# A change to a kernel

A Trainium2 kernel in raw Bass. Each change is traced through the code before it is run; then its result is given, and at the end why.

## The inputs

From the reference program:

~~~python
D_MODEL = 1024
BATCH = 1
SEQ = 256
DEPTH = 1
D_MIX = D_MODEL
C_CONV = D_MIX // 4
C_POOL = D_MIX // 4
C_ATTN = D_MIX - C_CONV - C_POOL
DIFF_HEADS = 4
DIFF_HEAD_DIM = C_ATTN // (2 * DIFF_HEADS)
CONV_WIDTH = 31
POOL_WINDOWS = (2, 4, 8, 16)
POOL_GROUP = C_POOL // len(POOL_WINDOWS)
N_IN = 2 * C_CONV + C_POOL + 3 * C_ATTN
N_EXPERT_GROUPS = 4
EXPERTS_PER_GROUP = 4
N_EXPERTS = N_EXPERT_GROUPS * EXPERTS_PER_GROUP
D_EXPERT = D_MODEL // 4
MOE_TOP_K = 2
ATTN_BLOCK = 128
NORM_EPS = 1e-6
DEPTH_2 = 2
HEAD_DIM = 64
A_Q_HEADS = 8
A_KV_HEADS = 2
WINDOW = 128
B_HEADS = 8
WIN_ROWS = 8
WIN_COLS = 16
QCOLS = 16
KCOLS = QCOLS + WIN_COLS
C_Q_HEADS = 8
C_KV_HEADS = 2
A_Q = A_Q_HEADS * HEAD_DIM
A_KV = A_KV_HEADS * HEAD_DIM
B_W = B_HEADS * HEAD_DIM
C_Q = C_Q_HEADS * HEAD_DIM
C_KV = C_KV_HEADS * HEAD_DIM
BRANCH_WIDTH = A_Q
N_BRANCH = 3
IN_SIZES = (A_Q, A_KV, A_KV, B_W, B_W, B_W, C_Q, C_KV, C_KV, N_BRANCH * D_MODEL)
D_FF = 2816
META = 16
BLOCK = 128
def setup_inputs(seed=0):
    out = dict(first_inputs(seed))
    for name, value in second_inputs(seed + 1).items():
        if name != "x":
            out[name + "_2"] = value
    return out
def setup_inputs(seed=0):
    import zlib
    import numpy as np
    out = dict(_drawn_inputs(seed))
    spreads = {}
    factors = {'conv_b': 3.695,
     'conv_ln_g': 4.726,
     'conv_ln_b': 7.047,
     'conv_pw_b': 3.74,
     'pool_scale': 3.844,
     'q_norm_g': 4.844,
     'k_norm_g': 4.341,
     'router_g_b': 8.0,
     'router_e_b': 8.0,
     'ffn1_norm_2': 6.122,
     'mix_norm_2': 8.0,
     'sink_a_2': 8.0,
     'rpb_b_2': 6.469,
     'qnorm_c_2': 8.0,
     'knorm_c_2': 8.0,
     'ffn2_norm_2': 6.295,
     'final_norm_2': 2.726}
    for name, (base, spread) in spreads.items():
        noise = np.random.default_rng([zlib.crc32(name.encode()), seed]).standard_normal(out[name].shape)
        drawn = base * np.exp(spread * noise) if base else spread * noise
        out[name] = __import__('jax').numpy.asarray(drawn.astype(out[name].dtype))
    for name, factor in factors.items():
        out[name] = (out[name] * factor).astype(out[name].dtype)
    return out
~~~

## The kernel

This version passes the check below. Parts that the changes do not touch are left out, as marked.

~~~python
from contextlib import ExitStack
import numpy as np
import concourse.bass as bass
from concourse import mybir
F32 = mybir.dt.float32
F32R = mybir.dt.float32r
I32 = mybir.dt.int32
ALU = mybir.AluOpType
ACT = mybir.ActivationFunctionType
AX = mybir.AxisListType
P = 128
D = 1024
KD = D // P
SEQ = 256
META = 16
L = SEQ + META
EPS = 1e-6
LAYERS = 2
HD = 64
FF = 2816
FT = FF // P
HEADS1 = 4
MOE_T = 4096 // P
# ... lines 24 to 29 stand in the diff
IN1, OUT1 = 18, 8
MOE_C = 2 * MOE_HALF + MOE_HALF * KD // BLK
# ... lines 32 to 34 left out
QKV_T, GATE_T = 24, 24
BRANCH_C, OUT_C = 3 * 4 * KD // BLK, KD
LAYER_C = 2 * FFN_C + QKV_T + GATE_T + BRANCH_C + OUT_C
CHUNKS = B1_CHUNKS + LAYERS * LAYER_C
# ... lines 39 to 41 left out
OUTS = B1_OUTS + LAYERS * LAYER_O
R_KA, R_KC, R_KB, R_QA, R_QC, R_QB = 0, 1, 2, 6, 10, 14
QKV_ORDER = ([("kA", 0), ("kC", 0)] + [("kB", t) for t in range(4)] + [("v", t) for t in range(6)]
# ... lines 45 to 57 stand in the diff
CASTC_IN_LAYER = 1 + QKV_EVENT_LIST.index(("castC", 0))
IN1_ORDER = ([("q", 0), ("k", 0), ("q", 1), ("k", 1), ("v", 0), ("v", 1), ("a", 0), ("g", 0), ("a", 1), ("g", 1),
              ("q", 2), ("k", 2), ("q", 3), ("k", 3), ("v", 2), ("v", 3), ("p", 0), ("p", 1)])
IN1_AT = {e: c for c, e in enumerate(IN1_ORDER)}
KEYS_A, KEYS_B = (4, 5, 0, 1), (2, 3, 6, 7)
MISC = ["stat", "sum0", "spread0", "spread1", "v0", "conv", "conv_mean", "conv_var", "sum1", "conv_spread",
        "spread2", "spread3", "v1", "pointwise"]
MISC_AT = {e: i for i, e in enumerate(MISC)}
B1_EVENTS = [("router", 0), ("gates_turn", 0)] + [("gates_cast", e) for e in range(8)]
B1E = {e: i for i, e in enumerate(B1_EVENTS)}
B1_AUX = len(B1_EVENTS)
# ... lines 69 to 73 left out
BRANCH_AT = {e: u for u, e in enumerate(BRANCH_ORDER)}
def pair_tiles(p):
    typ, t = p // 4, p % 4
    return typ, t, (R_QA, R_QB, R_QC)[typ] + t, (R_KA, R_KB + t, R_KC)[typ]
def v_column(typ, t, b):
# ... lines 79 to 85 stand in the diff
C_QN1 = C_PS + 2
C_SUB = C_QN1 + 2
C_LAM = C_SUB + 1
C_RB = C_LAM + 4
C_FIRST = C_RB + 20
# ... lines 91 to 98 stand in the diff
NM = M_MA + 3 * L
class Count:
    def __init__(self, start=0):
        self.n, self.term, self.stack = start, 0, []
    def up(self, k=1):
        self.n += k
        return k
# ... lines 106 to 116 left out
def build(nc, stream, xT, cols, mats, b1mats, rpbz, u_rows, out):
    with ExitStack() as ctx:
        def sb(name, shape, dt=F32):
            return ctx.enter_context(nc.sbuf_tensor(name, shape, dt))
        def sem(name):
            return ctx.enter_context(nc.semaphore(name))
# ... lines 123 to 130 left out
        qk = sb("qk", [P, 18, L])
        G = sb("G", [P, GATE_T, L])
# ... lines 133 to 138 left out
        col = sb("col", [P, NC])
        mat = sb("mat", [P, NM])
        small = sb("small", [P, 256])
        router_w = sb("router_w", [P, KD, 20])
        PS = ctx.enter_context(nc.psum_tensor("PS", [P, 8, 512], F32))
# ... lines 144 to 165 left out
        Sm = G[:, 21, :]
# ... lines 167 to 178 left out
        late = mat[:, M_TAB:M_TAB + 7 * L]
# ... lines 180 to 189 left out
        conv_ms, conv_rs = small[:, 184:186], small[:, 186:188]
        qk_gain = small[:, 188:190]
# ... lines 192 to 197 stand in the diff
        chunk_used = sem("chunk_used")
        out_free = sem("out_free")
        aux_out, aux_free = sem("aux_out"), sem("aux_free")
        h_landed = [sem(f"h_landed{i}") for i in range(4)]
        cols_landed, consts_landed = sem("cols_landed"), sem("consts_landed")
        warm_ready, x_squared = sem("warm_ready"), sem("x_squared")
        x_hi_done, x_lo_done = sem("x_hi_done"), sem("x_lo_done")
        squares_summed, rstd_done = sem("squares_summed"), sem("rstd_done")
# ... lines 206 to 211 stand in the diff
            sem("probs_ready"), sem("turned0_out"), sem("turned1_out"), sem("probsT_act"), sem("probsT_dve"))
        m_scores_out, m_logits_ready, m_exp_done, m_rden_ready, m_probs_ready, m_turned_out, m_probsT = (
# ... lines 214 to 222 left out
        half_summed, ones_landed = sem("half_summed"), sem("ones_landed")
# ... lines 224 to 241 left out
        dve_step, act_step, pool_step = sem("dve_step"), sem("act_step"), sem("pool_step")
# ... lines 243 to 275 left out
        def pair_hi(act, l, p):
            act.wait_ge(pv_out, l * PAIRS + p + 1)
            act.activation(a_hi[:, p, 0:SEQ], PS[:, 7, 0:SEQ], ACT.Copy).then_inc(o_hi_done, 1)
        def m_out(a, m):
            return a[:, 4 * m:4 * m + 4, SEQ:L], PS[:, 6, 0:64].rearrange("p (t i) -> p t i", t=4)
        def m_hi(act, l, m):
            act.wait_ge(m_pv_out, l * 3 + m + 1)
            to, of = m_out(a_hi, m)
            act.activation(to, of, ACT.Copy).then_inc(m_hi_done, 1)
        def sig(act, ob, l, k, nt):
            j = BRANCH_ORDER[k][1] * KD + BRANCH_ORDER[k][0]
            act.wait_ge(out_free, ob + (FFN_UP + KD + QKV_T + j + 1))
            act.activation(G[:, j, 0:nt], G[:, j, 0:nt], ACT.Sigmoid).then_inc(gate_sig, 1)
# ... lines 289 to 303 left out
        def _(sp):
            sp.dma_start(h[:, 0:2, :], xT[:, 0:2, :]).then_inc(h_landed[0], 16)
            sp.dma_start(col[:, :], cols).then_inc(cols_landed, 16)
            sp.dma_start(raw[:, 0, :], stream[0]).then_inc(raw_landed[0], 16)
            for i in range(1, 4):
# ... lines 309 to 321 stand in the diff
            sp.dma_start(Gf[:, 2048:4096], b1mats[:, 3328:5376]).then_inc(conv_w_landed, 16)
            sp.dma_start(bB[:, 0:1024], b1mats[:, 2048:3072]).then_inc(pool_consts_landed, 16)
            sp.dma_start(late[:, 1648:1904], b1mats[:, 3072:3328]).then_inc(pool_consts_landed, 16)
            for n in range(3 * RING, IN1 - 2):
                reload(n, n % RING)
            sp.wait_ge(setup_done, 1)
            sp.wait_ge(conv_input, 1)
            sp.dma_start(u_rows[0], U[:, 0, :]).then_inc(u_stored[0], 16)
            reload(IN1 - 2, (IN1 - 2) % RING)
            sp.wait_ge(conv_input, 2)
            sp.dma_start(u_rows[1], U[:, 1, :]).then_inc(u_stored[1], 16)
            for i in range(2):
                sp.wait_ge(u_stored[i], 16)
                for s in range(4):
                    src = bass.AP(u_rows.tensor, i * P * UW_T + s, [[UW_T, 32], [32 * UW_T, 4], [1, TAP_T]])
                    sp.dma_start(U4[i][32 * s:32 * s + 32, :, :], src).then_inc(taps_landed[i], 16)
# ... lines 338 to 340 left out
            sp.wait_ge(chunk_used, IN1 + OUT1 - 1)
            sp.dma_start(late, mats[:, M_TAB:]).then_inc(tables_landed, 16)
            with sp.Fori(8, STREAM // RING) as i:
# ... lines 344 to 347 left out
            for j in range(KD // 2):
                sp.wait_ge(out_ready, j + 1)
                sp.dma_start(out[:, 2 * j:2 * j + 2, :], qk[:, 2 * j:2 * j + 2, 0:SEQ]).then_inc(stored, 16)
            sp.wait_ge(stored, 16 * (KD // 2))
        @block.scalar
        def _(act):
            def split_hi(n, slot):
# ... lines 355 to 361 left out
                act.activation(w_hi[:, slot, :], raw[:, slot, :], ACT.Copy).then_inc(hi_done, 1)
            def norm_hi(v, m, o, n_tok=L):
                act.wait_ge(out_free, o + 1)
                act.activation(x_hi[:, m, 0:n_tok], h[:, m, 0:n_tok], ACT.Copy,
                               scale=col[:, bass.ds(C_G + v * KD + m, 1)]).then_inc(x_hi_done, 1)
            ff = Count()
            def ffn_up(c0, slot0, o, tiles, n_tok, one_split=False):
# ... lines 369 to 372 left out
                def turn(c, o, f, first):
                    for s in range(4):
# ... lines 375 to 380 left out
                        if s % 2 == 1 and not (first and s == 1 and one_split):
                            act.wait_ge(out_free, o + s)
# ... lines 383 to 410 left out
            def head_tile(c):
# ... lines 412 to 414 left out
                act.activation(qk[:, t, 0:SEQ], PS[:, c % 2, 0:SEQ], ACT.Copy).then_inc(qk_raw, 1)
                act.activation(head_sq[:, t % 4, :], PS[:, c % 2, 0:SEQ], ACT.Square).then_inc(in_free[c % 2], 1)
            def values_out(j):
                e = f"v{j}"
                act.wait_ge(misc_out, MISC_AT[e] + 1)
                act.activation(v1[:, :, 2 * j * P:2 * (j + 1) * P], PS[:, misc_bank(e), 0:512].rearrange("p (k c) -> p k c", k=2),
                               ACT.Copy).then_inc(misc_free[misc_bank(e) % 2], 1)
# ... lines 422 to 428 left out
            def probs1_out(hd):
                act.wait_ge(turned1_done, hd + 1)
                for m in range(2):
                    at = 6 * P * (hd % 2) + 3 * P * m
                    act.activation(PT[:, at:at + 3 * P], PS[:, pair_bank(hd, m), 0:3 * P], ACT.Copy).then_inc(probs1_copied, 1)
# ... lines 434 to 444 left out
            def conv_gates(i):
                c = IN1_AT["g", i]
                act.wait_ge(in_free[c % 2], in_bank_uses(c))
                act.activation(qk[:, 12 + i, 0:SEQ], qk[:, 12 + i, 0:SEQ], ACT.Sigmoid).then_inc(conv_gate, 1)
# ... lines 449 to 477 left out
            def h_square(m):
                act.wait_ge(out_free, m + 1)
# ... lines 480 to 540 left out
            act.activation(rstd[:, 0:SEQ], PS[:, 7, 0:SEQ], ACT.Copy).then_inc(rstd_done, 1)
# ... lines 542 to 546 left out
            act.wait_ge(out_free, OUT1 + 1)
            act.activation(S_sb[:, 0, 0, 0:SEQ], S_sb[:, 0, 0, 0:SEQ], ACT.Silu).then_inc(act_done, 1)
            act.wait_ge(aux_out, B1E["gates_turn", 0] + 1)
            act.activation(gates_T, PS[0:48, 5, 0:SEQ], ACT.Copy).then_inc(gates_hi, 1)
            split_hi(IN1 + OUT1 + 5, (IN1 + OUT1 + 5) % RING)
            def gates_out(half):
                for e in range(4 * half, 4 * half + 4):
                    k = B1E["gates_cast", e]
                    act.wait_ge(aux_out, k + 1)
                    act.activation(gates_bc[:, 2 * e:2 * e + 2, :], PS[:, 4 + k % 4, 0:512].rearrange("p (u t) -> p u t", u=2),
                                   ACT.Copy).then_inc(aux_free, 1)
# ... lines 558 to 565 left out
            def final_gain(m):
                act.wait_ge(out_free, OUTS - KD + m + 1)
                if m == KD - 1:
                    act.activation(S_sb[:, 0, 0, 0:SEQ], h[:, m, 0:SEQ], ACT.Square).then_inc(h_squared, 1)
                act.activation(qk[:, m, 0:SEQ], h[:, m, 0:SEQ], ACT.Copy,
                               scale=col[:, C_G + 8 * KD + m:C_G + 8 * KD + m + 1]).then_inc(final_gained, 1)
            for l in range(LAYERS):
                nt, units = tokens(l), meta_units(l)
                cb = l * LAYER_C + B1_CHUNKS
                ob = l * LAYER_O + B1_OUTS
                sl, bk = B2S, 0
# ... lines 577 to 588 stand in the diff
                    i = 4 * (p % 2) + 2 * b + qt
                    tile = S4[:, p % 2, b, qt, 0:L]
                    act.wait_ge(logits_ready, l * 48 + 4 * p + 2 * b + qt + 1)
                    act.activation(tile, tile, ACT.Exp, scale=-1.0, bias=minp[:, i:i + 1],
                                   accum_out=sump[:, i:i + 1]).then_inc(exp_done, nexp.up())
                def turned0(p):
                    act.wait_ge(turned0_out, l * PAIRS + p + 1)
                    act.activation(PT_b[0], PS[:, 6, 0:512], ACT.Copy).then_inc(probsT_act, 1)
                def m_exp(m):
# ... lines 598 to 603 left out
                    if m == 0:
                        act.activation(summ[:, 1:2], minm[:, 0:1], ACT.Exp,
                                       bias=col[:, bass.ds(l * 9 + (C_SINK + 8), 1)]).then_inc(m_exp_done, 1)
                def m_turned(m):
                    act.wait_ge(m_turned_out, l * 3 + m + 1)
                    if m == 1:
                        act.activation(PTm[0:META, 0:192], PS[0:META, 6, 0:192], ACT.Copy).then_inc(m_probsT, 2)
                        return
                    act.activation(PTm, PS[:, 6, 0:256], ACT.Copy).then_inc(m_probsT, 1)
                    act.activation(PTm2[0:META, :], PS[0:META, 6, 256:384], ACT.Copy).then_inc(m_probsT, 1)
# ... lines 614 to 617 left out
                def meta_queries(m):
                    if m == 2:
                        act.wait_ge(roped, l * 10 + 10)
                    act.activation(q_meta[:, m // 2, :].rearrange("p (t i) -> p t i", t=4),
                                   qk[:, (R_QA, None, R_QC)[m]:(R_QA, None, R_QC)[m] + 4, SEQ:L], ACT.Copy).then_inc(q_meta_done, 1)
                act.wait_ge(roped, l * 10 + 5)
                if units:
                    meta_queries(0)
                for s in range(PAIRS + 1):
# ... lines 627 to 643 left out
                    if s < 4:
                        for b in range(2):
                            i = 4 * (s % 2) + 2 * b
                            act.activation(snkp[:, i:i + 2], minp[:, i:i + 2], ACT.Exp,
                                           bias=col[:, bass.ds(l * 9 + (C_SINK + s + 4 * b), 1)]).then_inc(exp_done, nexp.up())
# ... lines 649 to 659 left out
                def mixed_hi(m):
                    act.wait_ge(mixed_ready, l * KD + m + 1)
                    act.activation(a_hi[:, 12 + m, 0:nt], S_sb[:, m % 2, 0, 0:nt], ACT.Copy).then_inc(mix_hi_done, 1)
# ... lines 663 to 682 left out
        def _(pe):
            ax = Count()
            def aux_begin():
                k = ax.n
                if not (isinstance(ax.now, int) and k < 4):
                    pe.wait_ge(aux_free, ax.now - 3)
                return 4 + k % 4
            def aux_end(mm):
                mm.then_inc(aux_out, ax.up())
# ... lines 692 to 703 left out
            def chunk8(n, slot, o, bk, n_tok, xh, xl, ready=None, lag=4, within=None):
                pe.wait_ge(lo_done, n + 1)
                if not isinstance(o, int) or o >= lag:
                    pe.wait_ge(out_free, o - (lag - 1))
# ... lines 708 to 715 left out
            def stat(v):
# ... lines 717 to 732 left out
            def down(cb, slot0, ob, bk0, kt, n_tok, abase, beside=None):
                blk = 0
                for m in range(KD):
                    for k in range(kt):
# ... lines 737 to 739 left out
                        if k == 0:
                            pe.wait_ge(out_free, ob + (m - 3))
# ... lines 742 to 763 left out
            def first_stat():
                pe.wait_ge(ones_landed, 16)
# ... lines 766 to 895 left out
            def beside_in(c):
                if c == 2:
                    first_stat()
                if c == 4:
                    pe.wait_ge(consts_landed, 16)
# ... lines 901 to 970 left out
            def router(k):
                pe.wait_ge(out_free, k + 1)
# ... lines 973 to 1007 left out
            def beside_first_turn(s):
# ... lines 1009 to 1014 left out
                if s == 3:
# ... lines 1016 to 1020 left out
                    pe.wait_ge(aux_free, B1E["gates_turn", 0] + 1)
# ... lines 1022 to 1030 left out
            for half in range(2):
# ... lines 1032 to 1034 left out
                     MOE_HALF, SEQ, ab, beside=None if half else (lambda m: gates_cast(1) if m == 1 else None))
                cb += MOE_C
# ... lines 1037 to 1043 stand in the diff
                ob = l * LAYER_O + B1_OUTS
                sl, bk = B2S, B2B
# ... lines 1046 to 1050 left out
                for t, (kind, i) in enumerate(QKV_ORDER):
                    chunk8(cb + (c + t), (sl + c + t) % RING, ob + (o + t), (bk + o + t) % 4, nt if kind[0] == "q" else L, x_hi, x_lo,
                           (x_lo_done, (l * 3 + 3) * KD) if t == 0 else None)
                    for what, i in QKV_EVENTS.get(t, []):
                        if what == "stat":
# ... lines 1056 to 1070 stand in the diff
                            pe.transpose(PS[:, b, P:2 * P], vs[:, P:2 * P], ident)
                            mm = pe.transpose(PS[0:META, b, 2 * P:3 * P], vs[:, 2 * P:L], ident)
                        elif what == "sumC":
                            pe.wait_ge(c_squared, l * 5 + 5)
                            for e in range(5):
                                mm = pe.matmul(PS[0:10, b, 0:L], mat[:, M_SEL16 + 17 * e:M_SEL16 + 17 * e + 10],
                                               G[:, e, :], start=(e == 0), stop=(e == 4))
                        else:
                            pe.wait_ge(c_rstd, l + 1)
                            for u in range(2):
                                mm = pe.matmul(PS[64 * u:64 * u + 64, b, 0:L],
                                               ident[0:10, 2 * i + u:2 * i + u + 1].to_broadcast([10, 64]),
                                               G[0:10, 9, :], start=True, stop=True)
                        aux_end(mm)
                c, o = c + QKV_T, o + QKV_T
                pe.wait_ge(out_free, ob + (o - 2))
                pe.wait_ge(aux_free, ax.now)
                pe.wait_ge(roped, l * 10 + 5)
                def scores_pair(p):
# ... lines 1090 to 1092 left out
                    if p == 8:
                        pe.wait_ge(roped, l * 10 + 10)
                    for qt in range(2):
                        for b in range(2):
                            pe.matmul(PS[:, 2 + 2 * b + qt, 0:L], qk[64 * b:64 * b + 64, rq, qt * P:(qt + 1) * P],
                                      qk[64 * b:64 * b + 64, rk, :], start=True, stop=True).then_inc(scores_out, 1)
# ... lines 1099 to 1201 left out
                for u, (m, n) in enumerate(BRANCH_ORDER):
# ... lines 1203 to 1209 left out
                    pe.wait_ge(out_free, ob + (o + u - 3))
# ... lines 1211 to 1243 left out
        def _(dve):
            st = Count()
            ax = Count()
            def step(ins):
                ins.then_inc(dve_step, st.up())
                dve.wait_ge(dve_step, st.now)
# ... lines 1250 to 1257 left out
            def aux_bank():
                dve.wait_ge(aux_out, ax.now + 1)
                return 4 + ax.n % 4
            def inverse_root(x, y, done, k, t0=None, t1=None):
                n, r = x.shape[1], x.shape[0]
                if t0 is None:
                    t0, t1 = G[0:r, 21, 0:n], G[0:r, 23, 0:n]
                    dve.wait_ge(aux_free, ax.now)
# ... lines 1266 to 1275 left out
            def mean_square(v):
                b = aux_bank()
                dve.tensor_scalar(ms, PS[:, b, 0:L], 1.0 / D, EPS, ALU.mult, ALU.add).then_inc(aux_free, ax.up())
                inverse_root(ms, rstd[:, :], rstd_done, 1)
                dve.wait_ge(rstd_done, v + 1)
            def residual(v, m, o, bk, coef, n_tok):
                dve.scalar_tensor_tensor(h[:, m, 0:n_tok], PS[:, bk, 0:n_tok], coef, h[:, m, 0:n_tok],
                                         ALU.mult, ALU.add).then_inc(out_free, 1)
                if v is not None:
                    dve.wait_ge(out_free, o + 1)
                    norm_lo(v, m)
            ff = Count()
            def ffn_up(cb, slot0, ob, bk0, tiles, n_tok, v=None, experts=None, one_split=False, beside=None):
                def finish(b, f, k):
                    dve.wait_ge(a_hi_done, ff.now + k)
                    dve.tensor_tensor(a_lo[:, bass.ds(f, 1), 0:n_tok], S_sb[:, b, 2:3, 0:n_tok],
                                      a_hi[:, bass.ds(f, 1), 0:n_tok].bitcast(F32), ALU.subtract).then_inc(a_lo_done, 1)
                def turn(c, o, i, first):
                    f = i * 2
                    for s in range(4):
# ... lines 1296 to 1306 left out
                        if s % 2 == 0:
                            if first and s == 0 and experts == 0:
                                dve.wait_ge(rstd_done, 2)
                            dve.tensor_tensor(S_sb[:, b, 0, 0:n_tok], ps, rstd[:, 0:n_tok], ALU.mult).then_inc(out_free, 1)
# ... lines 1311 to 1314 left out
                        up = S_sb[:, b, 1:2, 0:n_tok]
                        if experts is None:
                            dve.tensor_tensor(S_sb[:, b, 1, 0:n_tok], ps, scale, ALU.mult).then_inc(out_free, 1)
                        else:
                            dve.tensor_tensor(up, PS[:, (bk0 + s) % 4:(bk0 + s) % 4 + 1, 0:n_tok], scale, ALU.mult).then_inc(out_free, 1)
                        dve.wait_ge(out_free, o + (s + 1))
# ... lines 1321 to 1342 left out
            dve.memset(small[:, :], 0.0).then_inc(dve_step, st.up())
# ... lines 1344 to 1375 left out
                misc_read("stat", dve.tensor_scalar(eps_ms.unsqueeze(2), PS[:, b, L:L + 4].rearrange("p (u x) -> p u x", u=2)[:, :, 0:1],
                                                    EPS / D, EPS * EPS, ALU.mult, ALU.add))
# ... lines 1378 to 1382 left out
            def head_roots(j):
                e = f"sum{j}"
                b = misc(e)
                if j == 0:
                    dve.wait_ge(misc_free[misc_bank("stat") % 2], misc_uses("stat"))
# ... lines 1388 to 1407 left out
            def logits(hd):
# ... lines 1409 to 1411 left out
                for m in range(2):
                    b = pair_bank(hd, m)
                    for qt in range(2):
                        k, e = (qt + 1) * P, 2 * m + qt
                        dve.tensor_tensor_reduce(B1S(hd, m, qt, k), PS[:, b, qt * P:qt * P + k], alibi[:, hd, qt, 0:k],
                                                 -0.125, 3.0e38, ALU.add, ALU.min, b1c(hd, e)).then_inc(logits1_ready, 1)
# ... lines 1418 to 1468 left out
            def conv_mix_lo():
# ... lines 1470 to 1472 left out
                for i in range(2):
                    dve.scalar_tensor_tensor(a_lo[:, i, 0:SEQ], PS[:, b, i * SEQ:(i + 1) * SEQ], col[:, C_PWB + i:C_PWB + i + 1],
                                             a_hi[:, i, 0:SEQ].bitcast(F32), ALU.add, ALU.subtract).then_inc(conv_lo, 1)
# ... lines 1476 to 1483 left out
            def out1_tile(m):
# ... lines 1485 to 1488 left out
                dve.scalar_tensor_tensor(h[:, m, 0:SEQ], out1_acc(m), 1.0, h[:, m, 0:SEQ], ALU.mult, ALU.add).then_inc(out_free, 1)
                dve.wait_ge(out_free, m + 1)
# ... lines 1491 to 1584 left out
            dve.scalar_tensor_tensor(router_cols(20, 20), PS[:, b, 32:52], rs_t[:, 1:2], col[:, C_RB:C_RB + 20], ALU.mult, ALU.add)\
               .then_inc(aux_free, ax.up())
            split_lo(IN1 + OUT1 + 3, (IN1 + OUT1 + 3) % RING)
            dve.wait_ge(aux_free, ax.now)
# ... lines 1589 to 1598 left out
            def router_gates():
# ... lines 1600 to 1622 left out
                dve.tensor_tensor(gates_T[32:48, :], PS[32:48, b, 0:SEQ], gates_T[32:48, :].bitcast(F32), ALU.subtract)\
                   .then_inc(aux_free, ax.up())
                split_lo(IN1 + OUT1 + 5, (IN1 + OUT1 + 5) % RING)
                ax.up()
                dve.wait_ge(aux_free, ax.now)
            def gates_cast(half):
                ax.up(4 if half else 3)
                dve.wait_ge(aux_free, ax.now)
# ... lines 1631 to 1637 left out
            assert ax.n == B1_AUX
            dve.memset(biasB[:, :, :, SEQ:L], 0.0).then_inc(setup_done, 1)
            dve.wait_ge(tables_landed, 16)
            for l in range(LAYERS):
                nt, units = tokens(l), meta_units(l)
                cb = l * LAYER_C + B1_CHUNKS
                ob = l * LAYER_O + B1_OUTS
                sl, bk = B2S, B2B
# ... lines 1646 to 1652 stand in the diff
                        mean_square(l * 3 + 3)
                        step(dve.tensor_scalar(small[:, 68:77], col[:, bass.ds(l * 9 + C_SINK, 9)], -1.0, None, ALU.mult))
# ... lines 1655 to 1657 left out
                    dst = vstage[i % 2] if kind == "v" else qk[:, R_OF[kind] + i, 0:n]
                    if kind == "qB":
                        dve.scalar_tensor_tensor(dst, ps, 0.125, rstd[:, 0:n], ALU.mult, ALU.mult).then_inc(out_free, 1)
                    else:
                        dve.tensor_tensor(dst, ps, rstd[:, 0:n], ALU.mult).then_inc(out_free, 1)
                    for what, i in QKV_EVENTS.get(t, []):
# ... lines 1664 to 1677 stand in the diff
                               .then_inc(aux_free, ax.up())
                        elif what == "sumC":
                            dve.tensor_scalar(G[0:10, 8, :], PS[0:10, b, 0:L], 1.0 / HD, EPS, ALU.mult, ALU.add)\
                               .then_inc(aux_free, ax.up())
# ... lines 1682 to 1690 stand in the diff
                    i = 4 * (p % 2) + 2 * b + qt
                    if p < 4:
                        bias = mat[:, M_MA + qt * L:M_MA + (qt + 1) * L]
                        init = small[:, 68 + p + 4 * b:69 + p + 4 * b]
                    elif p < 8:
# ... lines 1696 to 1700 left out
                    dve.tensor_tensor_reduce(S4[:, p % 2, b, qt, 0:L], PS[:, 2 + 2 * b + qt, 0:L], bias,
                                             -1.0 if 4 <= p < 8 else -0.125, init, ALU.add, ALU.min,
# ... lines 1703 to 1732 left out
                def rden_pair(p):
                    i = 4 * (p % 2)
                    nexp.up(6 if p < 4 else 4)
                    dve.wait_ge(exp_done, l * 56 + nexp.n)
                    total = sump
                    if p < 4:
                        total = snkp
                        step(dve.tensor_tensor(snkp[:, i:i + 4], sump[:, i:i + 4], snkp[:, i:i + 4], ALU.add))
                    dve.reciprocal(denp[:, i:i + 4], total[:, i:i + 4]).then_inc(rden_ready, 1)
                def m_rden(m):
                    dve.wait_ge(m_exp_done, l * 4 + (2, 3, 4)[m])
                    if m == 0:
                        step(dve.tensor_tensor(summ[:, 0:1], summ[:, 0:1], summ[:, 1:2], ALU.add))
                    if m == 1:
                        step(dve.tensor_reduce(summ[0:48, :], Sm[0:48, 0:64].rearrange("p (t k) -> p t k", t=4), AX.X, ALU.add))
# ... lines 1748 to 1750 left out
                def turned1(p):
                    dve.wait_ge(turned1_out, l * PAIRS + p + 1)
                    dve.tensor_copy(PT_b[1], PS[:, 6, 0:512]).then_inc(probsT_dve, 1)
# ... lines 1754 to 1759 stand in the diff
                        m_logits(units[s - 1])
                    if s - 3 in units:
# ... lines 1762 to 1787 left out
                for s in range(BRANCH_C):
# ... lines 1789 to 1795 left out
                    for u in (2 * s, 2 * s + 1):
# ... lines 1797 to 1800 left out
                        dve.tensor_tensor(S_sb[:, m % 2, n, 0:nt], PS[:, (bk + o + u) % 4, 0:nt], G[:, n * KD + m, 0:nt],
                                          ALU.mult).then_inc(out_free, 1)
# ... lines 1803 to 1817 left out
            dve.tensor_scalar(ms_t.unsqueeze(2), PS[:, b, 0:4].rearrange("p (u x) -> p u x", u=2)[:, :, 0:1], 1.0 / D, EPS,
                              ALU.mult, ALU.add).then_inc(aux_free, ax.up())
            dve.wait_ge(aux_free, ax.now)
# ... lines 1821 to 1827 left out
        def _(pool):
            st = Count()
            def step(ins):
                ins.then_inc(pool_step, st.up())
                pool.wait_ge(pool_step, st.now)
            def sum_squares(o, n=KD):
                for m in range(n):
                    if o is not None:
                        pool.wait_ge(out_free, o + (m + 1))
# ... lines 1837 to 1865 left out
            for t in range(2):
# ... lines 1867 to 1869 left out
                for g in range(2 * t + 2):
                    nxt, r0 = (UW, UQ)[g % 2], 2 * w - 1
                    p0 = 64 if g == 2 * t + 1 else 0
                    step(pool.tensor_tensor(nxt[p0:P, t, r0:L], last[p0:P, t, r0:L], last[p0:P, t, r0 - w:L - w], ALU.add))
# ... lines 1874 to 1878 left out
            for m in range(1, KD - 1):
                pool.wait_ge(h_squared, m + 1)
                ins = pool.tensor_tensor(acc[:, 0:SEQ], squares[:, 0, :] if m == 1 else acc[:, 0:SEQ], squares[:, m, :], ALU.add)
# ... lines 1882 to 1886 left out
            pool.wait_ge(tables_landed, 16)
            for l in range(LAYERS):
# ... lines 1889 to 1900 stand in the diff
                        pool.wait_ge(m_rden_ready, l * 3 + m + 1)
                        if m == 1:
# ... lines 1903 to 1914 left out
                for m in range(KD):
                    total = S_sb[:, m % 2, 0, 0:nt]
                    for n in (1, 2):
                        pool.wait_ge(out_free, ro + (BRANCH_AT[m, n] + 1))
                        ins = pool.tensor_tensor(total, total, S_sb[:, m % 2, n, 0:nt], ALU.add)
# ... lines 1920 to 1924 left out
                sum_squares(ob + (LAYER_O - KD), KD if l < LAYERS - 1 else KD - 1)
def dense_mask(allowed):
    return np.where(allowed, 0.0, -1.0e30).astype(np.float32)
def by_query_tile(a):
# ... lines 1929 to 1931 left out
    return full.reshape(n, P, -1).transpose(1, 0, 2).reshape(P, -1)
def constants():
    c = np.zeros((P, NM), np.float32)
# ... lines 1935 to 1942 stand in the diff
    for t in range(4):
        c[:, M_SEL4 + 4 * t + t] = 1.0
    pos = np.concatenate([np.arange(SEQ) + META, np.arange(META)])
# ... lines 1946 to 1948 left out
    def table(dim, where):
        inv = np.float32(10000.0) ** (-np.arange(0, dim, 2, dtype=np.float32) / np.float32(dim))
        ang = (where.astype(np.float32)[None, :] * inv[:, None]).astype(np.float32)
        cos, sin = np.cos(ang), np.sin(ang)
# ... lines 1953 to 1959 stand in the diff
    band = dense_mask(band)
    c[:, M_MA:M_MA + 2 * L] = by_query_tile(band[:SEQ])
    c[:, M_MA + 2 * L:M_MA + 3 * L] = np.tile(band[SEQ:], (8, 1))
    return c
def neighbourhood_bias(rpb):
    tq = np.arange(SEQ)
# ... lines 1966 to 1970 left out
    full = np.full((LAYERS, 8, SEQ, SEQ), -1.0e30, np.float32)
    full[:, :, ok] = rpb[:, :, dr[ok], dc[ok]]
    return full.reshape(LAYERS, 8, 2, P, SEQ).transpose(0, 1, 3, 2, 4)
def block1_constants():
    c = np.zeros((P, 2048 + 512), np.float32)
    tq = np.arange(SEQ)
# ... lines 1977 to 1981 left out
    for g, win in enumerate((2, 4, 8, 16)):
# ... lines 1983 to 1988 left out
def kernel(**inputs):
# ... lines 1990 to 1995 left out
    def put(blocks):
        nonlocal at
        n = blocks.shape[0] // BLK
        stream[at:at + n] = blocks.reshape(n, BLK, P, P).transpose(0, 2, 1, 3)
        at += n
    def put_w(w):
        put(tiles(w).reshape(-1, P, P))
# ... lines 2003 to 2010 left out
    put(w[:, KEYS_B, :, :].reshape(-1, P, P))
    for half in range(2):
        es = range(8 * half, 8 * half + 8)
        for e in es:
            g, u = tiles(a["w_gate"][0, e]), tiles(a["w_up"][0, e])
            put(np.stack([g, u], 1).reshape(-1, P, P))
        put_w(a["w_down"][0, 8 * half:8 * half + 8].reshape(-1, D))
    def ffn(w_in, w_out):
        g, u = tiles(w_in[:, :FF]), tiles(w_in[:, FF:])
        put(np.stack([g, u], 1).reshape(-1, P, P))
        put_w(w_out)
    pairs = np.concatenate([np.r_[64 * t:64 * t + 64, 64 * (t + 4):64 * (t + 4) + 64] for t in range(4)])
    for l in range(LAYERS):
# ... lines 2024 to 2029 stand in the diff
        wb = [tiles(x) for x in wb]
        put(np.concatenate([wb[n][m] for m, n in BRANCH_ORDER]))
# ... lines 2032 to 2035 left out
    col = np.zeros((P, NC), f)
    def by_tile(v):
        return v.reshape(-1, P).T
    gains = [a["attn_norm_g"][0], a["ffn_norm_g"][0]]
    for l in range(LAYERS):
        gains += [a["ffn1_norm_2"][l], a["mix_norm_2"][l], a["ffn2_norm_2"][l]]
    gains.append(a["final_norm_2"])
# ... lines 2043 to 2050 stand in the diff
        col[:, at_:at_ + 2] = by_tile(a[name][0])
    col[:, C_QN1] = np.tile(a["q_norm_g"][0], 2)
    col[:, C_QN1 + 1] = np.tile(a["k_norm_g"][0], 2)
    col[:, C_SUB] = a["attn_sub_norm_g"][0]
    for k, name in enumerate(("lambda_q1", "lambda_k1", "lambda_q2", "lambda_k2")):
        col[:64, C_LAM + k] = a[name][0]
    col[:, C_RB:C_RB + 20] = np.concatenate([a["router_g_b"][0], a["router_e_b"][0]])[None, :]
    col[:, C_FIRST:C_FIRST + 4] = np.arange(4, 0, -1)[None, :]
    for e in range(16):
        col[[e, 32 + e], C_SEL + e] = 1.0
    rw = np.concatenate([a["router_g_w"][0], a["router_e_w"][0]], axis=1)
    col[:, C_RW:] = rw.reshape(KD, P, 20).transpose(1, 0, 2).reshape(P, -1)
    b1 = np.zeros((P, 2048 + 512 + 512 + 256 + 2048), f)
    b1[:, :2560] = block1_constants()
    b1[:, 2560:3072] = a["conv_pw_w"][0].reshape(2, P, 256).transpose(1, 0, 2).reshape(P, -1)
# ... lines 2066 to 2069 left out
    taps[:CONVW] = a["conv_w"][0].reshape(CONVW, 2, 4, 32)
    taps = taps.reshape(TAPS, 4, 2, 4, 32).transpose(1, 4, 2, 3, 0)
    cw = np.zeros((4, 32, 2, 4, TAPS, 32), f)
    ch = np.arange(32)
    cw[:, ch, :, :, :, ch] = taps.transpose(1, 0, 2, 3, 4)
    b1[:, 3328:5376] = cw.reshape(P, -1)
# ... lines 2076 to 2089 left out
~~~

## The check

Each version is built for the chip and then run in the instruction-level simulator with its race detector on. The run must end, and the outputs must be finite and agree with the reference within bounds. A version can fail by a data race, a semaphore race, a deadlock, NaN or inf, wrong values, a read of memory that it has not written, or a refusal by the build. The simulator fills memory that was never written with NaN and refuses most reads of bytes that still belong to an earlier tile. The race detector takes semaphore waits and drains, with what follows from them, as order. Queue order serves between TensorE's matmuls and transposes, except in the row-tile case below; on another engine it does not order a compute instruction's write after an earlier compute instruction's read, whatever the distance. It also counts as data races, when nothing orders them, two engines on one PSUM bank and 32-partition quadrant, reads included; two matmuls from different row tiles of one tiling mode into one bank and quadrant; and two Pool instructions in which different Q7 cores both read or both write the same 16 partitions, the cores being counted from each operand's start partition. A wait on an engine's compute instruction covers its earlier compute instructions. Most reads of SBUF or PSUM bytes last written under another tensor's name are refused, padding included.

## Change 1, to the kernel above

~~~diff
--- before.py
+++ after.py
@@ -24,6 +24,8 @@
 MOE_HALF = MOE_T // 2
 CONVW = 31
 LAM_INIT = 0.2
+AXIAL = np.r_[0:16, 32:48, 16:32, 48:64]
+ACROSS = (np.arange(HD) + HD // 2) % HD
 BLK = 8
 RING = 4
 AHEAD = 3
@@ -45,13 +47,16 @@
              + [("qC", t) for t in range(4)] + [("qA", t) for t in range(4)] + [("qB", t) for t in range(4)])
 R_OF = {"kA": R_KA, "kC": R_KC, "kB": R_KB, "qA": R_QA, "qC": R_QC, "qB": R_QB}
 C_TILES = [R_KC] + [R_QC + t for t in range(4)]
-QKV_EVENTS = {0: [("stat", 0)], 4: [("swapA", R_KA)], 16: [("sumC", 0)]}
+ROPE_TILES = [R_KA] + [R_QA + t for t in range(4)] + C_TILES
+ROPES = len(ROPE_TILES)
+SCALED_AT = {0: 0, 1: 1, 2: 2, 3: 3, 5: 4, 6: 5, 7: 6, 8: 7, 9: 8, 4: 9}
+SWAP_ORDER = [0, 5, 6, 7, 8, 9, 1, 2, 3, 4]
+SWAP_AT = {2: 0, 3: 5, 13: 6, 14: 7, 15: 8, 16: 9, 17: 1, 18: 2, 19: 3, 20: 4}
+ROPE_AT = {4: [0], 18: [1], 19: [2], 20: [3], 21: [4]}
+QKV_EVENTS = {0: [("stat", 0)], 16: [("sumC", 0)]}
 for _t in range(6):
     QKV_EVENTS[7 + _t] = [("v", _t)]
-for _t in range(4):
-    QKV_EVENTS[17 + _t] = [("swapA", R_QA + _t)]
-QKV_EVENTS[20] += [("castC", i) for i in range(5)]
-QKV_EVENTS[22] = [("swapC", r) for r in C_TILES]
+QKV_EVENTS[20] = [("castC", i) for i in range(5)]
 QKV_EVENT_LIST = [e for t in range(QKV_T) for e in QKV_EVENTS.get(t, [])]
 AUX_QKV = len(QKV_EVENT_LIST)
 LAYER_A = 2 + AUX_QKV
@@ -79,7 +84,7 @@
     return (2 + t if typ == 1 else (0 if typ == 0 else 1)) * P + 64 * b
 C_G = 0
 C_QN = C_G + 9 * KD
-C_SINK = C_QN + 2 * LAYERS
+C_SINK = C_QN + 4 * LAYERS
 C_CONVB = C_SINK + 9 * LAYERS
 C_LNG, C_LNB, C_PWB = C_CONVB + 2, C_CONVB + 4, C_CONVB + 6
 C_PS = C_PWB + 2
@@ -91,8 +96,8 @@
 C_SEL = C_FIRST + 4
 C_RW = C_SEL + 16
 NC = C_RW + KD * 20
-M_ID, M_ONES, M_PA, M_PC = 0, P, 2 * P, 3 * P
-M_SEL16 = 4 * P
+M_ID, M_ONES = 0, P
+M_SEL16 = 2 * P
 M_SEL4 = M_SEL16 + 9 * 17
 M_TAB = M_SEL4 + 16
 M_MA = M_TAB + 4 * L
@@ -192,6 +197,8 @@
         squares = qk[:, 0:KD, 0:SEQ]
         def router_cols(at, n):
             return S_f[:, 1664 + at:1664 + at + n]
+        def swap_tile(k):
+            return G[:, 10 + k, :]
         gates_bc = Gf[:, 0:16 * SEQ].rearrange("p (e t) -> p e t", e=16)
         raw_landed = [sem(f"raw_landed{s}") for s in range(RING)]
         hi_done, lo_done = sem("hi_done"), sem("lo_done")
@@ -206,6 +213,7 @@
         act_done, a_ready = sem("act_done"), sem("a_ready")
         a_hi_done, a_lo_done = sem("a_hi_done"), sem("a_lo_done")
         c_squared, c_rstd, roped = sem("c_squared"), sem("c_rstd"), sem("roped")
+        swapped, swap_scaled = sem("swapped"), sem("swap_scaled")
         scores_out, logits_ready, exp_done, rden_ready = (
             sem("scores_out"), sem("logits_ready"), sem("exp_done"), sem("rden_ready"))
         probs_ready, turned0_out, turned1_out, probsT_act, probsT_dve = (
@@ -309,13 +317,13 @@
                 sp.dma_start(h[:, 2 * i:2 * i + 2, :], xT[:, 2 * i:2 * i + 2, :]).then_inc(h_landed[i], 16)
             for s in range(1, RING):
                 sp.dma_start(raw[:, s, :], stream[s]).then_inc(raw_landed[s], 16)
-            sp.dma_start(mat[:, 0:M_PA], mats[:, 0:M_PA]).then_inc(ones_landed, 16)
+            sp.dma_start(mat[:, 0:M_SEL16], mats[:, 0:M_SEL16]).then_inc(ones_landed, 16)
             def reload(n, slot):
                 sp.wait_ge(lo_done, n - (RING - 1))
                 sp.dma_start(raw[:, slot, :], stream[n]).then_inc(raw_landed[slot], 16)
             for n in range(RING, 2 * RING):
                 reload(n, n % RING)
-            sp.dma_start(mat[:, M_PA:M_TAB], mats[:, M_PA:M_TAB]).then_inc(consts_landed, 16)
+            sp.dma_start(mat[:, M_SEL16:M_TAB], mats[:, M_SEL16:M_TAB]).then_inc(consts_landed, 16)
             sp.dma_start(alibi, b1mats[:, 0:2048].rearrange("p (h t k) -> p h t k", h=4, t=2)).then_inc(alibi_landed, 16)
             for n in range(2 * RING, 3 * RING):
                 reload(n, n % RING)
@@ -577,12 +585,19 @@
                 ffn_up(cb, sl, ob, FT, L)
                 down(cb + FFN_UP, (sl + FFN_UP) % RING, ob + FFN_UP, FT, l * 3 + 3)
                 c, o = FFN_C, FFN_UP + KD
+                def swap(k):
+                    act.wait_ge(out_free, ob + (o + (0, 16, 17, 18, 19, 1, 12, 13, 14, 15)[k] + 1))
+                    for g in range(4):
+                        act.activation(swap_tile(k)[32 * g:32 * g + 32, :], qk[32 * (g ^ 1):32 * (g ^ 1) + 32, ROPE_TILES[k], :],
+                                       ACT.Copy).then_inc(swapped, 1)
                 for t, (kind, i) in enumerate(QKV_ORDER):
                     split_hi(cb + (c + t + AHEAD), (sl + c + t + AHEAD) % RING)
                     if kind in ("kC", "qC"):
                         e = 0 if kind == "kC" else 1 + i
                         act.wait_ge(out_free, ob + (o + t + 1))
                         act.activation(G[:, e, :], qk[:, R_OF[kind] + i, :], ACT.Square).then_inc(c_squared, 1)
+                    if t in SWAP_AT:
+                        swap(SWAP_AT[t])
                 c, o = c + QKV_T, o + QKV_T
                 nexp = Count()
                 def exp_tile(p, b, qt):
@@ -1037,7 +1052,6 @@
                 ob += 2 * MOE_HALF + KD
                 ab += MOE_HALF
             assert ax.n == B1_AUX, (ax.n, B1_AUX)
-            castC_at = B1_AUX + CASTC_IN_LAYER
             for l in range(LAYERS):
                 nt, units = tokens(l), meta_units(l)
                 cb = l * LAYER_C + B1_CHUNKS
@@ -1056,15 +1070,7 @@
                             stat(l * 3 + 3)
                             continue
                         b = aux_begin()
-                        if what in ("swapA", "swapC"):
-                            if what == "swapA":
-                                tt = 0 if i == R_KA else 16 + i - R_QA
-                                pe.wait_ge(out_free, ob + (o + tt + 1))
-                            else:
-                                pe.wait_ge(aux_free, l * LAYER_A + (castC_at + C_TILES.index(i) + 1))
-                            perm = mat[:, M_PA:M_PA + P] if what == "swapA" else mat[:, M_PC:M_PC + P]
-                            mm = pe.matmul(PS[:, b, 0:L], perm, qk[:, i, :], start=True, stop=True)
-                        elif what == "v":
+                        if what == "v":
                             pe.wait_ge(out_free, ob + (o + 6 + i + 1))
                             vs = vstage[i % 2]
                             pe.transpose(PS[:, b, 0:P], vs[:, 0:P], ident)
@@ -1646,7 +1652,11 @@
                 ffn_up(cb, sl, ob, bk, FT, L, l * 3 + 2)
                 down(cb + FFN_UP, (sl + FFN_UP) % RING, ob + FFN_UP, (bk + FFN_UP) % 4, FT, 0.5, l * 3 + 3, L)
                 c, o = FFN_C, FFN_UP + KD
-                swaps = 0
+                def swap_there(k):
+                    dve.wait_ge(swapped, l * 4 * ROPES + 4 * (SWAP_ORDER.index(k) + 1))
+                def rope(k):
+                    swap_there(k)
+                    dve.tensor_tensor(swap_tile(k), swap_tile(k), mat[:, M_TAB + L:M_TAB + 2 * L], ALU.mult).then_inc(swap_scaled, 1)
                 for t, (kind, i) in enumerate(QKV_ORDER):
                     split_lo(cb + (c + t + AHEAD), (sl + c + t + AHEAD) % RING)
                     if t == 0:
@@ -1664,14 +1674,7 @@
                         if what == "stat":
                             continue
                         b = aux_bank()
-                        if what in ("swapA", "swapC"):
-                            tab = M_TAB + (0 if what == "swapA" else 2 * L)
-                            if swaps >= 3:
-                                dve.wait_ge(roped, l * 10 + swaps - 2)
-                            dve.tensor_tensor(G[:, 17 + swaps % 3, :], PS[:, b, 0:L], mat[:, tab + L:tab + 2 * L], ALU.mult)\
-                               .then_inc(aux_free, ax.up())
-                            swaps += 1
-                        elif what == "v":
+                        if what == "v":
                             step(dve.tensor_copy(v_tok[:, 0:2, i * P:(i + 1) * P],
                                                  PS[:, b, 0:2 * P].rearrange("p (k c) -> p k c", k=2)))
                             dve.tensor_copy(v_tok[0:META, 2, i * P:(i + 1) * P], PS[0:META, b, 2 * P:3 * P])\
@@ -1682,9 +1685,14 @@
                             inverse_root(G[0:10, 8, :], G[0:10, 9, :], c_rstd, 1)
                         else:
                             r = C_TILES[i]
-                            gn = bass.ds(l * 2 + C_QN + (1 if i == 0 else 0), 1)
+                            gn, gs = (bass.ds(l * 4 + C_QN + x + (1 if i == 0 else 0), 1) for x in (0, 2))
+                            swap_there(5 + i)
+                            dve.scalar_tensor_tensor(swap_tile(5 + i), swap_tile(5 + i), col[:, gs], PS[:, b, 0:L],
+                                                     ALU.mult, ALU.mult).then_inc(swap_scaled, 1)
                             dve.scalar_tensor_tensor(qk[:, r, :], qk[:, r, :], col[:, gn], PS[:, b, 0:L],
                                                      ALU.mult, ALU.mult).then_inc(aux_free, ax.up())
+                    for k in ROPE_AT.get(t, []):
+                        rope(k)
                 c, o = c + QKV_T, o + QKV_T
                 nexp = Count()
                 def logits_tile(p, b, qt):
@@ -1754,6 +1762,8 @@
                     dve.tensor_copy(PT2[0:META, :], PS[0:META, 7, 0:2 * SEQ]).then_inc(probsT_dve, 1)
                 def gate_out(j):
                     dve.wait_ge(chunk_used, cb + (c + j + 1))
+                    if j == 10:
+                        dve.wait_ge(roped, l * ROPES + ROPES)
                     dve.tensor_tensor(G[:, j, 0:nt], PS[:, j % 2, 0:nt], rstd[:, 0:nt], ALU.mult).then_inc(out_free, 1)
                 for s in range(PAIRS + 1):
                     if s - 1 in units:
@@ -1889,12 +1899,14 @@
                 nt, units = tokens(l), meta_units(l)
                 ob = l * LAYER_O + B1_OUTS
                 sum_squares(ob + FFN_UP)
-                SWAPS = [(k, e) for k, e in enumerate(QKV_EVENT_LIST) if e[0] in ("swapA", "swapC")]
-                for n, (k, (what, i)) in enumerate(SWAPS):
-                    tab = M_TAB + (0 if what == "swapA" else 2 * L)
-                    pool.wait_ge(aux_free, l * LAYER_A + (B1_AUX + 1 + k + 1))
+                for k, i in enumerate(ROPE_TILES):
+                    tab = M_TAB + (0 if k < 5 else 2 * L)
+                    pool.wait_ge(swap_scaled, l * ROPES + SCALED_AT[k] + 1)
+                    if k >= 5:
+                        pool.wait_ge(aux_free, l * LAYER_A + (B1_AUX + CASTC_IN_LAYER + k - 5 + 1))
+                        step(pool.tensor_tensor(swap_tile(k), swap_tile(k), mat[:, tab + L:tab + 2 * L], ALU.mult))
                     step(pool.tensor_tensor(qk[:, i, :], qk[:, i, :], mat[:, tab:tab + L], ALU.mult))
-                    pool.tensor_tensor(qk[:, i, :], qk[:, i, :], G[:, 17 + n % 3, :], ALU.add).then_inc(roped, 1)
+                    pool.tensor_tensor(qk[:, i, :], qk[:, i, :], swap_tile(k), ALU.add).then_inc(roped, 1)
                 for s in range(PAIRS):
                     if s - 1 in units:
                         m = units[s - 1]
@@ -1935,8 +1947,6 @@
     c[:, M_ID:M_ID + P] = np.eye(P)
     c[:, M_ONES:M_ONES + P] = 1.0
     p = np.arange(P)
-    c[(p + 32) % 64 + p // 64 * 64, M_PA + p] = 1.0
-    c[(p + 16) % 32 + p // 32 * 32, M_PC + p] = 1.0
     for t in range(8):
         c[p, M_SEL16 + 17 * t + 2 * t + p // 64] = 1.0
     c[:, M_SEL16 + 17 * 8 + 16] = HD / 256
@@ -1953,7 +1963,7 @@
         return np.concatenate([cos, cos]), np.concatenate([-sin, sin])
     cosA, sinA = table(64, pos)
     (cr, sr), (cc, sc) = table(32, row), table(32, column)
-    for k, a in enumerate((cosA, sinA, np.concatenate([cr, cc]), np.concatenate([sr, sc]))):
+    for k, a in enumerate((cosA, sinA, np.concatenate([cr, cc])[AXIAL], np.concatenate([sr, sc])[AXIAL])):
         c[:, M_TAB + k * L:M_TAB + (k + 1) * L] = np.concatenate([a, a])
     real = t >= 0
     band = (np.abs(pos[:, None] - pos[None, :]) <= 128) | ~real[None, :]
@@ -2024,6 +2034,7 @@
         ffn(a["ffn1_w_in_2"][l], a["ffn1_w_out_2"][l])
         w = a["w_in_2"][l]
         qa, ka, va, qb, kb, vb, qc, kc, vc, gates = np.split(w, np.cumsum([512, 128, 128, 512, 512, 512, 512, 128, 128]), axis=1)
+        kc, qc = (x.reshape(D, -1, HD)[:, :, AXIAL].reshape(D, -1) for x in (kc, qc))
         for part in (ka, kc, kb, va, vc, vb, qc[:, pairs], qa[:, pairs], qb, gates):
             put_w(part)
         wb = [a["w_branch_2"][l, 0][pairs], a["w_branch_2"][l, 1], a["w_branch_2"][l, 2][pairs]]
@@ -2043,8 +2054,10 @@
     for v, g in enumerate(gains):
         col[:, C_G + v * KD:C_G + (v + 1) * KD] = by_tile(g)
     for l in range(LAYERS):
-        col[:, C_QN + 2 * l] = np.tile(a["qnorm_c_2"][l], 2)
-        col[:, C_QN + 2 * l + 1] = np.tile(a["knorm_c_2"][l], 2)
+        for k, name in enumerate(("qnorm_c_2", "knorm_c_2")):
+            g = a[name][l][AXIAL]
+            col[:, C_QN + 4 * l + k] = np.tile(g, 2)
+            col[:, C_QN + 4 * l + 2 + k] = np.tile(g[ACROSS], 2)
         col[:, C_SINK + 9 * l:C_SINK + 9 * l + 8] = a["sink_a_2"][l][None, :]
         col[:, C_SINK + 9 * l + 8] = np.repeat(a["sink_a_2"][l], META)
     for at_, name in ((C_CONVB, "conv_b"), (C_LNG, "conv_ln_g"), (C_LNB, "conv_ln_b"), (C_PWB, "conv_pw_b"), (C_PS, "pool_scale")):
~~~

### Trace

1. Hunks, in order.
- Constants: `AXIAL`, `ACROSS`.
- Schedule: `ROPE_TILES` (10 tiles: kA, four qA, kC, four qC), `SCALED_AT`, `SWAP_ORDER`, `SWAP_AT`, `ROPE_AT`; the swap events leave `QKV_EVENTS`, so `AUX_QKV` and `LAYER_A` shrink.
- Columns: `C_QN` takes 4 columns a layer, so `C_SINK` and later offsets move. Matrices: `M_PA`, `M_PC` go, `M_SEL16 = 2 * P`.
- `swap_tile(k)` = `G[:, 10 + k, :]`; semaphores `swapped`, `swap_scaled`.
- SP: the two loads of `mat` are cut at `M_SEL16`.
- ScalarE: `swap(k)` copies 32-partition blocks of `qk` into `swap_tile(k)`, `swapped` +4.
- TensorE: permutation matmuls and their waits go.
- VectorE: `swap_there`, `rope`, a new product in castC, `gate_out` waits on `roped` at j == 10.
- Pool: loop over `ROPE_TILES` with `swap_scaled` waits, an extra sine product for k >= 5.
- Host: permutations and `AXIAL` order for tables, weights and gains.

2. Algebra. Is a 32-block exchange the right rotation for both kinds? For A the old permutation was `(p + 32) % 64`, equal to block `g ^ 1`. For C, `AXIAL` puts row first half at 0:16, column first half at 16:32, row second half at 32:48, column second half at 48:64. A shift of 32 then pairs the halves of each axis. The `cosC` and `sinC` tables take the same order, as do kc, qc and the gains; vc is untouched. Scores and head squares do not depend on a common order. The swapped operand needs the gain of its source, and `g[ACROSS]` gives it. `gn` is column `4l + {0,1}` and `gs` is `4l + 2 + {0,1}`, as filled on the host. Closed.

3. Layout and legality. `mat[:, 0:256]` and `mat[:, 256:M_TAB]` together cover everything before `M_TAB`. The ACT copies have 32-partition starts at 0, 32, 64 and 96, input and output both SBUF. The VectorE product has one SBUF tensor, one PSUM tensor and a [P, 1] scalar, so only one PSUM tensor input, within the PSUM rule of the Trainium skill. The column count grows by four. Closed.

4. Space of `swap_tile`. G[10..19] is used; printed neighbours in the QKV window are G[0..4] (squares), G[8], G[9], G[21], G[23]. `gates_bc` covers 4096 of Gf, into G[15], but the experts' scale reads precede `out_free` increments which ScalarE waits on. Gates overwrite G[10] onward only after `dve.wait_ge(roped, l * ROPES + ROPES)`. The views in lines 144 to 165, 167 to 178 and 180 to 189 are left out; nothing printed collides.

5. ScalarE swap timing. Tile positions in `QKV_ORDER`: kA 0, kC 1, kB 2-5, v 6-11, qC 12-15, qA 16-19, qB 20-23. The tuple `(0, 16, 17, 18, 19, 1, 12, 13, 14, 15)[k]` matches. `SWAP_AT` at t = 2 does k = 0, t = 3 does 5, t = 13..16 do 6..9, t = 17..20 do 1..4; this is `SWAP_ORDER`. Targets of `swapped`: k=0 gives 4, k=5 gives 8, k=9 gives 24, k=1 gives 28, k=2 gives 32, k=3 gives 36, k=4 gives 40. Each wait on `out_free` is for a tile at least one trip earlier. Does VectorE wait for a swap that waits for VectorE? At t = 18, `rope(1)` needs 28, from ACT trip 17, which needs out_free of tile 16, already incremented. At t = 20, `rope(3)` needs 36, from ACT trip 19, needing tile 18. No cycle in the printed lines.

6. castC reads and writes. `swap_there(5 + i)` precedes the overwrite of `qk[:, r, :]`, so the ACT read of that tile has finished; the Square read of it comes earlier on ACT and a wait covers earlier instructions. Pool for k >= 5 also waits on `aux_free` at `B1_AUX + CASTC_IN_LAYER + k - 5 + 1`. The list is stat, v0..v5, sumC, castC0..4, so castC0 is index 8, and `CASTC_IN_LAYER` is 9; with the one norm aux before the list the count is B1_AUX + 10 for castC0. Correct, and it covers both products.

7. Order of `swap_scaled` on VectorE, run by hand for l = 0. The loop body first runs `for what, i in QKV_EVENTS.get(t, [])` and only after it `for k in ROPE_AT.get(t, []): rope(k)`.
- t = 4: rope(0), value 1.
- t = 18: rope(1), value 2.
- t = 19: rope(2), value 3.
- t = 20: events castC0..castC4 come first (`QKV_EVENTS[20] = [("castC", i) for i in range(5)]`), values 4, 5, 6, 7, 8; then rope(3), value 9.
- t = 21: rope(4), value 10.

8. Do the Pool targets match? `SCALED_AT = {0: 0, 1: 1, 2: 2, 3: 3, 5: 4, ... 9: 8, 4: 9}`, so Pool waits for 1, 2, 3, 4 for k = 0..3, for 10 at k = 4, and for 5..9 at k = 5..9. The table puts rope(3) before the castC products; the loop puts it after them. For k = 3 the line `pool.wait_ge(swap_scaled, l * ROPES + SCALED_AT[k] + 1)` asks for 4, which castC0 satisfies. The scaling of tile 3 is the ninth increment. The targets of k = 5..8 are one increment late, which is harmless; k = 9 asks for 9, also safe; k = 4 asks for 10, correct.

9. Is tile 3 ordered some other way? Pool at k = 3 has no `aux_free` wait, since that is under `if k >= 5`. It runs `qk[:, i, :] * cos` with i = R_QA + 2, waits on its own step, then adds `swap_tile(3)`, that is G[:, 13, :]. VectorE's writer is `dve.tensor_tensor(swap_tile(k), swap_tile(k), ...)` for k = 3, issued after four more castC steps, each waiting `aux_out`. Of VectorE's own instructions, order through castC0 covers none after it: of the ropes, up to rope(2), whose `swapped` wait was 32. So the VectorE write of G[13] and the Pool read of G[13] have no order.

10. The ACT side has the same gap. The copies of tile 3 take `swapped` from 32 to 36. At castC0 VectorE has observed 32 at most. ACT therefore may still be reading `qk[:, R_QA + 2, :]` while Pool multiplies it in place, and ACT's write of G[13] is unordered with Pool's read as well. The write of that qk tile by VectorE at t = 18 is ordered, since it precedes castC0.

11. Does the later `roped` chain help? TensorE waits `roped >= l * 10 + 5`, after Pool's own use of tile 3, so it orders consumers only. Layer 1 repeats the case with targets 14 against 19. Nothing in steps 2 to 6 stops the run before this point.

12. Weighing. The algebra, counts for castC, and the swap chain hold. The one fault is the disagreement between `SCALED_AT[3] = 3` and the place of `rope(3)` after the five castC events. It lets Pool use G[13] and qA tile 2 without order against VectorE and ScalarE, on every schedule as far as waits go. Unscaled values would also follow in the add if Pool ran first, but with the race detector on, the forecast is that unordered accesses to SBUF are reported first.

Verdict before the run: it fails with a data race (chance of passing: 4 in 100).

### Result

The version failed with a data race.

~~~text
RaceCondition: Single-core race (core 0)
WRITE(G) without proper synchronization with prior op READ(G) which is Pool instruction #68, but this WRITE is only synchronized with Pool instructions through #60.
Prior Instruction I-15911 :  PL TensorTensor wait:S[pool_step]>=50 out=[dt.float32@qk_set+2176:[[4896, 128], [1, 272]]] in=[dt.float32@qk_set+2176:[[4896, 128], [1, 272]], dt.float32@G_set+3536:[[6528, 128], [1, 272]]] op=AluOpType.add  update:S[roped]++1
Current Instruction I-13965 : DVE TensorTensor wait:S[swapped]>=36 out=[dt.float32@G_set+3536:[[6528, 128], [1, 272]]] in=[dt.float32@G_set+3536:[[6528, 128], [1, 272]], dt.float32@mat_set+697:[[2329, 128], [1, 272]]] op=AluOpType.mult  update:S[swap_scaled]++1
~~~

## Trying a fix

Steps 7 to 9 found it. `G_set+3536` is 13 × 272, `G[:, 13, :]`. The DVE write with `swapped` >= 36 is rope(3); it is ordered only through Pool #60, while Pool #68 is tile 3's add. `SCALED_AT` must rank the five castC products before rope(3).

~~~diff
--- before.py
+++ after.py
@@ -50,5 +50,5 @@
 ROPE_TILES = [R_KA] + [R_QA + t for t in range(4)] + C_TILES
 ROPES = len(ROPE_TILES)
-SCALED_AT = {0: 0, 1: 1, 2: 2, 3: 3, 5: 4, 6: 5, 7: 6, 8: 7, 9: 8, 4: 9}
+SCALED_AT = {0: 0, 1: 1, 2: 2, 5: 3, 6: 4, 7: 5, 8: 6, 9: 7, 3: 8, 4: 9}
 SWAP_ORDER = [0, 5, 6, 7, 8, 9, 1, 2, 3, 4]
 SWAP_AT = {2: 0, 3: 5, 13: 6, 14: 7, 15: 8, 16: 9, 17: 1, 18: 2, 19: 3, 20: 4}
~~~

Pool now waits for 9 at k = 3 and 10 at k = 4, and for 4 to 8 at the C tiles, matching VectorE's order in both layers. The wait for 9 also covers ScalarE's copies through `swapped` 36. VectorE waits on `roped` in no printed line before rope(4), so no cycle appears. The remaining risk is a left-out view sharing G[10] to G[19], which the first race could hide. Chance of passing: 87 in 100.

The patched version passed the check.

The run confirms the new order in the simulator, no chip run having been made, and shows no fault over the left-out views. It cures the fault: Pool waits for `rope(3)`'s own increment. Pool's work on tile 3 now also comes after all five castC products, since VectorE issues them before `rope(3)`; the old target of 4 was met by castC0. The cause's "must rank" is too strong: the printed code also allows the `ROPE_AT` loop before the event loop, with the table left as it was.

## Why change 1 failed

A wait for a count stands for the instruction that makes that increment, in the order in which VectorE raises the semaphore; this follows from the code. Before the change Pool took its `aux_free` counts from `QKV_EVENT_LIST`, which is built from `QKV_EVENTS`, the table that also drove VectorE's loop. A chip would be harmed: the Trainium skill's architecture page says engines run in parallel and synchronise only through semaphores, so Pool can add an unscaled tile.

The trace in hindsight. Step 8 decided it, setting the table's place for `rope(3)` against step 7's hand count, and step 9 named the tile, G[13]. Steps 7, 8 and 9 hold. Step 10's gap on the ScalarE side is very likely false, and so is step 12 where it adds ScalarE to VectorE.

Step 10 looked only at `swapped`. ScalarE copies tile 3 in trip 19, before its `split_hi` of trip 20. VectorE's `split_lo` for the same chunk stands at the top of trip 20, before castC0. Its lines are left out, but it needs that `w_hi`, so its wait likely covers the copies. castC0's increment then orders them before Pool. The message fits this: `rope(3)` runs only after the copies, so copies unordered with Pool would likely have been reported before its write.

Step 4 rested on left-out views of G and partly on unprinted reads of `gates_bc`. The patched version uses the same `swap_tile` slots and passes, which settles that doubt in the simulator.

To carry over. When several kinds of instruction raise one semaphore and a table gives each its count, run the producer's loop by hand through the trip where two kinds meet, and compare each increment with the table.
